# A change to a kernel

A Trainium2 kernel in raw Bass. Each change is traced through the code before it is run; then its result is given, and at the end why.

## The inputs

From the reference program:

~~~python
D_MODEL = 1024
BATCH = 1
SEQ = 256
DEPTH = 1
D_MIX = 2 * D_MODEL
ML_HEADS = 4
ML_DV = D_MODEL // ML_HEADS
ML_DQK = ML_DV // 2
ML_QK = ML_HEADS * ML_DQK
ML_WIDTH = ML_HEADS * ML_DV
SSM_WIDTH = D_MIX - ML_WIDTH
SSM_HEADDIM = 64
SSM_HEADS = SSM_WIDTH // SSM_HEADDIM
SSM_GROUPS = 4
SSM_STATE = 128
SSM_CONV_DIM = SSM_WIDTH + 2 * SSM_GROUPS * SSM_STATE
CONV_K = 5
CHUNK = 128
N_EXPERTS = 64
TOP_K = 8
N_EXPERT_GROUPS = 8
TOPK_GROUPS = 4
D_EXPERT = D_MODEL // 4
ROUTED_SCALE = 2.5
MOE_BLOCK = 512
LN_EPS = 1e-5
RMS_EPS = 1e-5
ALPHA = (2 * DEPTH) ** 0.25
BETA = (8 * DEPTH) ** -0.25
IN_SIZES = (ML_QK, ML_QK, ML_WIDTH, ML_WIDTH, 2 * ML_HEADS, 2 * ML_HEADS, SSM_WIDTH, SSM_CONV_DIM, 2 * SSM_HEADS)
IN_SCALES = (D_MODEL ** -0.5,) * 8 + (0.1 * D_MODEL ** -0.5,)
IN_SPLITS = tuple(int(s) for s in np.cumsum(IN_SIZES)[:-1])
D_IN_PROJ = sum(IN_SIZES)
kernel_name = 'hymba_mlstm_mamba2_moe_encoder_block'
~~~

The reference program's inputs, by name, type and shape:

~~~text
x: float32 [1, 256, 1024]
w_in: float32 [1, 1024, 6192]
ml_i_bias: float32 [1, 8]
ml_f_bias: float32 [1, 8]
ml_norm_w: float32 [1, 1024]
conv_w: float32 [1, 5, 2048]
conv_b: float32 [1, 2048]
dt_bias: float32 [1, 32]
a_log: float32 [1, 32]
d_skip: float32 [1, 16]
ssm_norm_w: float32 [1, 1024]
w_out: float32 [1, 2048, 1024]
ln1_g: float32 [1, 1024]
ln1_b: float32 [1, 1024]
w_router: float32 [1, 1024, 64]
router_bias: float32 [1, 64]
w_exp_gate: float32 [1, 64, 1024, 256]
w_exp_up: float32 [1, 64, 1024, 256]
w_exp_down: float32 [1, 64, 256, 1024]
w_sh_gate: float32 [1, 1024, 256]
w_sh_up: float32 [1, 1024, 256]
w_sh_down: float32 [1, 256, 1024]
ln2_g: float32 [1, 1024]
ln2_b: float32 [1, 1024]
~~~

## The kernel

This version passes the check below. Parts that the changes do not touch are left out, as marked.

~~~python
from contextlib import ExitStack
import concourse.bass as bass
from concourse import mybir
F32 = mybir.dt.float32
F32R = mybir.dt.float32r
BF16 = mybir.dt.bfloat16
I32 = mybir.dt.int32
ALU = mybir.AluOpType
ACT = mybir.ActivationFunctionType
AX_X = mybir.AxisListType.X
P = 128
D = 1024
S = 256
T = S // P
KD = D // P
H = 4
DV = D // H
# ... lines 18 to 25 left out
E = 64
# ... lines 27 to 33 left out
R = P // 2
# ... lines 35 to 40 left out
KIB = 256
O_RING = 0
O_XT = 72 * KIB
O_XPAD = 80 * KIB
O_XBC = O_XPAD + CT * (S + 4)
O_V = O_XBC + CT * S
O_QK = O_V + T * H * (DV + 1)
# ... lines 48 to 57 left out
O_ROWS = O_MORE + 8 * KIB
# ... lines 59 to 72 left out
M = P // 2
STATIC = 8
STATIC_B = STATIC // 2
STATIC_AT = (0, 1, 3, 4)
BETWEEN = 2
PER = 3
RJ = 8
LOOP0 = 5
EXTRA = 0
NARROW = 68
NJ = 144
PARTS = 3
PLACES = 22
PAIRED_FROM = 6
WHOLE_FROM = 10
# ... lines 88 to 96 stand in the diff
    ctx = ExitStack()
    with ctx:
        def sem(name):
            return ctx.enter_context(nc.semaphore(name))
        def small(name, shape, dt=F32):
            return ctx.enter_context(nc.sbuf_tensor(name, shape, dt))
        arena = ctx.enter_context(nc.sbuf_tensor("arena", [P, O_END], F32))
# ... lines 104 to 107 left out
        def at(off, *dims, rows=P):
            n = 1
            for d in dims:
                n *= d
            v = arena[0:rows, off:off + n]
            if len(dims) == 2:
                v = v.rearrange("p (a b) -> p a b", a=dims[0])
            elif len(dims) == 3:
                v = v.rearrange("p (a b c) -> p a b c", a=dims[0], b=dims[1])
            return v
        apart = small("apart", [P, UNIT])
        bank = [ctx.enter_context(nc.psum_tensor(f"bank{i}", [P, 512], F32)) for i in range(8)]
# ... lines 120 to 139 left out
        rows = [at(o, 2, 4, S) for o in (O_RING + 64 * KIB, O_XBC)]
# ... lines 141 to 151 left out
        col_d = at(O_ROWS, S, rows=R)
        col_o = at(O_ROWS + S, S, rows=R)
        row_t = at(O_ROWS + 2 * S, S, rows=R)
        tmp = [at(O_W + i * S, S, rows=R) for i in range(16)]
        g_z, g_nz, g_u, g_w, g_r, g_s, g_s2, g_p, g_sp, g_dec, g_cum, g_x, g_it, g_m, g_tr, g_zero = tmp
        wgi = at(O_HML, KD, 2 * R)
# ... lines 158 to 167 stand in the diff
        o_pk += 5 * NJ
        gateT = at(o_pk, S, rows=E)
        o_pk += S
        def packed(name, off, *dims):
            return nc.alloc_sbuf_tensor_at(name, [P, *dims], BF16, offset=arena_at + 4 * off)
# ... lines 173 to 179 stand in the diff
        gate = at(O_QK, T, E)
        rk = at(O_QK + 128, T, E)
        score = at(O_QK + 256, T, E)
        choice = at(O_QK + 384, E)
        cand = at(O_QK + 448, E)
        top8 = at(O_QK + 512, EG, 8)
        marked = at(O_QK + 576, E)
        grp = at(O_QK + 768, EG + TOPG)
        grp_marked = at(O_QK + 784, EG + TOPG)
        rkJ = at(O_QK + 896, T, NJ)
        gateJ = at(O_QK + 896 + T * NJ, T, NJ)
        onehotT = [rounded(f"onehotT{i}", O_QK + 896 + 2 * T * NJ + i * 256, T, P) for i in range(2)]
        h_part = [nc.alloc_sbuf_tensor_at(f"h_part{i}", [P, T, D], BF16,
# ... lines 193 to 195 left out
        onehotb = [nc.alloc_sbuf_tensor_at(f"onehotb{i}", [P, T, P], BF16, offset=arena_at + 4 * (o_mo + i * P))
# ... lines 197 to 205 left out
        iota = at(O_ROWS + 512, M)
        gcol = at(O_ROWS + 576, 1)
        eid = nc.alloc_sbuf_tensor_at("eid", [P, NJ], I32, offset=arena_at + 4 * (O_ROWS + 592))
        ident = small("ident", [P, P])
        identb = small("identb", [P, P], BF16)
        negm = small("negm", [P, 2, P], BF16)
        nidentb = negm[:, 0, :]
# ... lines 213 to 226 left out
        selb = small("selb", [P, T, E], BF16)
        before = small("before", [P, P], BF16)
        onesb = small("onesb", [P, P], BF16)
# ... lines 230 to 235 left out
        s_vec = sem("s_vec")
# ... lines 237 to 247 left out
        free = [sem(f"free{i}") for i in range(PLACES)]
# ... lines 249 to 254 left out
        jobs_ready = sem("jobs_ready")
# ... lines 256 to 289 left out
        consts_ready = sem("consts_ready")
# ... lines 291 to 306 left out
        h_part2 = sem("h_part2")
        sh_gu = sem("sh_gu")
        sel_bf = sem("sel_bf")
        rank_ready = sem("rank_ready")
        gate_parts = sem("gate_parts")
        s_pool = sem("s_pool")
        onehot_ready = sem("onehot_ready")
        gather_ready = sem("gather_ready")
# ... lines 315 to 326 left out
        moe_first = sem("moe_first")
        yhi_ready = sem("yhi_ready")
        ylo_ready = sem("ylo_ready")
# ... lines 330 to 335 stand in the diff
        DOWN = slice(KD * 512, KD * 512 + 2 * D)
        CPAIR, VSTEP, OSTEP, ZSTEP = 1, 13, 17, 21
        ZROWS = ((ZSTEP, ZSTEP + 1), (ZSTEP + 2,), (ZSTEP + 3,), ())
# ... lines 339 to 342 left out
        SRC = {(d, t): [b for b, (bd, _, bt, _) in enumerate(BLOCKS) if (bd, bt) == (d, t)]
               for d in range(2) for t in range(T)}
        FIRST_B = STATIC_B + PER * LOOP0 + EXTRA // 2 + T
        TURN_B = 2 * PER
# ... lines 347 to 362 left out
        def shared(b, turn):
            return b - SHARED_B if turn is None and SHARED_B <= b < SHARED_B + T else None
# ... lines 365 to 374 left out
        def closes(b, turn):
            return turn is not None and b == TURN_B - 1
        def flushes(b, turn):
            return closes(b, turn) or (turn is None and b == FIRST_B - 1)
        def width(b, turn):
            if turn is None and b < FIRST_B:
                return BATCHES[b][1]
            return TURN[(b if turn is not None else b - FIRST_B) % TURN_B][1]
        def loads_of(b, turn):
            w = width(b, turn)
            if shared(b, turn):
# ... lines 386 to 394 stand in the diff
        def take(turn, b, whole):
            nonlocal c
            for i, third in enumerate(whole):
                at_c = c % PLACES
                if i == 0 or at_c == len(PLACE_AT) or PLACE_AT[at_c] != PLACE_AT[at_c - 1] + UNIT:
                    first = at_c
                    signals[first] += 1
# ... lines 402 to 407 stand in the diff
            order[True, b] = []
        static_loads = [(b, whole) for b in STATIC_AT for whole in loads_of(b, None)]
        for b, whole in static_loads[:PLACES]:
            take(None, b, whole)
        for whole in loads_of(BETWEEN, None):
            take(None, BETWEEN, whole)
        c = 2 * PLACES
        for b, whole in static_loads[PLACES:]:
            take(None, b, whole)
        for b in range(STATIC_AT[-1] + 1, FIRST_B):
            for whole in loads_of(b, None):
                take(None, b, whole)
        before_turns = [fills[:], signals[:]]
        for b in range(TURN_B):
# ... lines 422 to 430 stand in the diff
            i, n, _, _ = spot[turn is None, b, part, q]
            return n if turn is None else turn * turn_fills[i] + n
        def signal(b, turn, part, q):
            return full[spot[turn is None, b, part, q][2]]
        def landed(b, turn, part, q):
            _, _, i, n = spot[turn is None, b, part, q]
# ... lines 437 to 440 left out
        assert all(home(TURN_B - 1, 0, part, q) not in (LN2_AT, RESULT) for part in range(PARTS) for q in range(LAST))
        block = ctx.enter_context(nc.Block())
        @block.sync
        def _(sp):
# ... lines 445 to 449 left out
            for u in range(1, UNITS):
                if u == 2:
                    sp.dma_start(ident[:], a["ident"]).then_inc(s_ident, 16)
# ... lines 453 to 468 left out
            def third(e, part):
                src = a["we"][e] if isinstance(e, int) else a["we"][bass.ds(e, 1)].rearrange("o p n -> (o p) n")
                return src[:, part * UNIT:(part + 1) * UNIT]
            def load_first(c):
                s, part, q = c // 6, c % 6 // 2, c % 2
                b = STATIC_AT[s]
                i = home(b, None, part, q)
                if uses(b, None, part, q):
                    sp.wait_ge(free[i], uses(b, None, part, q))
                sp.dma_start(place[i], third(2 * s + q, part)).then_inc(signal(b, None, part, q), 16)
            def load_batch(b, turn):
                w = width(b, turn)
                jobs = {}
                for whole in order[turn is None, b]:
# ... lines 483 to 491 stand in the diff
                            c = column(b, turn) + q
                            sp.reg_load(number[q], eid[0:1, c:c + 1] if turn is None else eid[0:1, bass.ds(c, 1)])
                            jobs[q] = sp.snap(number[q], min_val=0, max_val=E - 1)
                        src = a["we"][bass.ds(jobs[q], 1)].rearrange("o p n -> (o p) n")
                    i = home(b, turn, part, q)
# ... lines 497 to 500 left out
                for part in (1, 2):
                    for half in range(2):
                        c = slice(half * D, (half + 1) * D)
                        for q in range(w):
                            i = home(b, turn, part, q)
                            dst, src = place[i][:, c], third(jobs[q], part)[:, c]
                            if half == 0:
                                sp.wait_ge(free[i], uses(b, turn, part, q))
# ... lines 509 to 547 left out
            sp.wait_ge(h_part2, 2 * T)
# ... lines 549 to 560 left out
            sp.wait_ge(free[LN2_AT], n_turns * turn_fills[LN2_AT] + before_turns[0][LN2_AT])
            sp.dma_start(place[LN2_AT], a["ln"][:, 2 * D:4 * D].to_broadcast([P, 2 * D])).then_inc(s_ln2, 16)
# ... lines 563 to 568 left out
        def _(pool):
# ... lines 570 to 572 left out
            nc.gpsimd.memset(onesb[:], 1.0).then_inc(pads_ready, 1)
            pool.wait_ge(proj_ready, 2)
            pool.dma_start(identb[:], a["ident"]).then_inc(s_mask, 16)
            pool.dma_start(negm[:], a["negm"]).then_inc(s_mask, 16)
            pool.dma_start(chan[:], a["chan"]).then_inc(s_vec, 16)
            pool.dma_start(rbias[:], a["rbias"].to_broadcast([P, E])).then_inc(s_vec, 16)
            pool.dma_start(nrm, a["nrm"].to_broadcast([P, D])).then_inc(s_vec, 16)
            pool.dma_start(before[:], a["before"]).then_inc(s_vec, 16)
# ... lines 581 to 597 left out
            nc.gpsimd.memset(ones, 1.0).then_inc(consts_ready, 1)
# ... lines 599 to 607 left out
            nc.gpsimd.tensor_scalar(nidentb, identb[:], -1.0, None, ALU.mult).then_inc(consts_ready, 1)
            pool.wait_ge(ssm_ready, G)
            pool.dma_start(at(O_XPAD, 2 * D), a["ln"][:, 0:2 * D].to_broadcast([P, 2 * D])).then_inc(s_late, 16)
# ... lines 611 to 616 left out
            nc.gpsimd.iota(iota, [[1, M]], base=1, channel_multiplier=0,
                           allow_small_or_imprecise_dtypes=True).then_inc(consts_ready, 1)
            halves = [slice(0, 512), slice(512, D)]
            for half in range(2):
                c = halves[half]
                pool.wait_ge(h_part0, 1 + half)
                nc.gpsimd.tensor_tensor(h_rest[:, c], h[:, 0, c], h_part[0][:, 0, c], ALU.subtract).then_inc(h_rest0, 1)
            for half in range(2):
                c = halves[half]
                pool.wait_ge(h_part1, 1 + half)
                nc.gpsimd.tensor_tensor(h_part[2][:, 0, c], h_rest[:, c], h_part[1][:, 0, c], ALU.subtract
                                        ).then_inc(h_part2, 1)
            pool.wait_ge(var_ready, 3)
            pool.dma_start(pk, a["pk"]).then_inc(s_pk, 16)
            pool_chain = [0]
            def pool_link(ins):
                ins.then_inc(s_pool, 1)
# ... lines 634 to 650 left out
        def _(pe):
# ... lines 652 to 754 left out
            for g in range(G):
# ... lines 756 to 766 left out
                for c in range(2):
                    ps = bank[6 + g % 2][:, c * S:(c + 1) * S]
                    for d, s, first, last in ((0, 0, True, False), (0, 1, False, False),
                                              (1, 0, False, False), (1, 1, False, True)):
                        for i in range(2):
                            j = 2 * c + i
                            rows_i = slice(i * HP, (i + 1) * HP)
                            if d == s:
                                to = ps[rows_i, :].rearrange("p (u t) -> p u t", u=T)
                                mv_w = both[d][:, :, j, :]
                            else:
                                to = ps[rows_i, s * P:(s + 1) * P]
                                mv_w = wf[2 if d == 0 else 3][:, j, :]
                            col = (4 * g + j) * HP
                            mm = nc.tensor.matmul(to, xdt[:, d, s, col:col + HP], mv_w, start=first, stop=last,
                                                  skip_group_check=True)
# ... lines 783 to 812 left out
            for k in range(SPLIT_K):
# ... lines 814 to 817 left out
                if k == SQUARES_AFTER:
                    pe.wait_ge(consts_ready, 1)
# ... lines 820 to 838 left out
            def logits(t):
# ... lines 840 to 843 left out
                for k in range(KD):
                    if k % 4 == 0:
                        pe.wait_ge(misc_evac, M_H + 2 * t + k // 4 + 1)
                    mm = nc.tensor.matmul(bank[6][:, t * E:(t + 1) * E], hT[:, k, t * P:(t + 1) * P],
                                          wr[:, k, :], start=(k == 0), stop=(k == KD - 1))
# ... lines 849 to 887 stand in the diff
                        nc.tensor.matmul(bank[4 + 2 * t + half][:, :], identb[:],
                                         h_part[i][:, t, half * 512:(half + 1) * 512],
                                         start=False, stop=False, skip_group_check=True)
            def token_tables():
                pe.wait_ge(rk_ready, 1)
                for t in range(T):
                    mm = nc.tensor.transpose(bank[3][0:E, t * P:(t + 1) * P], rk[:, t, :], ident[:])
                mm.then_inc(tokT_ready, 1)
            def token_gates():
                pe.wait_ge(gates_done, T)
                pe.wait_ge(tokT_read, 1)
                for t in range(T):
                    mm = nc.tensor.transpose(bank[3][0:E, S + t * P:S + (t + 1) * P], gate[:, t, :], ident[:])
# ... lines 901 to 908 stand in the diff
                pe.wait_ge(tokT_read, 1)
                for t in range(T):
                    c = bank[4][:, t * NJ:(t + 1) * NJ]
                    nc.tensor.matmul(c, rkT[0:E, t * P:(t + 1) * P], chosen_b[0:E, :], start=True, stop=False)
                    nc.tensor.matmul(c, onesb[0:E, :], shift_b[0:E, :], start=False, stop=True)
                mm = nc.tensor.matmul(bank[4][0:1, T * NJ:(T + 1) * NJ], number_b[0:E, 0:1], chosen_b[0:E, :],
                                      start=True, stop=True)
                mm.then_inc(rank_table, 1)
            def gate_tables():
                pe.wait_ge(tokT_read, 2)
                pe.wait_ge(chosen_ready, 1)
                for t in range(T):
# ... lines 921 to 935 stand in the diff
                    for i in range(3):
                        mm = nc.tensor.matmul(bank[1 + half][:, (k % 4) * P:(k % 4 + 1) * P],
                                              h_part[i][:, t, k * P:(k + 1) * P], identb[:],
                                              start=(i == 0), stop=(i == 2))
                mm.then_inc(gather_ready, 1)
            def scatter(t, v, halves=(0, 1), first=False):
                for part in (y_hi, y_lo):
                    for half in halves:
                        mm = nc.tensor.matmul(bank[4 + 2 * t + half][:, :], onehotT[v][:, t, :],
# ... lines 945 to 956 stand in the diff
                first = turn is None and b == 0
                t_all = shared(b, turn)
                scatters = not first and shared(b - 1, turn) is None
# ... lines 960 to 962 left out
                at_q = [[home(b, turn, part, q) for q in range(w)] for part in range(PARTS)]
                rows = [slice(q * m, (q + 1) * m) for q in range(w)]
                def gather_next():
                    t_next = shared(b + 1, turn)
                    if t_next is None:
                        pe.wait_ge(onehot_ready, routed(b + 1, turn) + 1)
# ... lines 969 to 980 left out
                if not first:
                    gather_next()
                    pe.wait_ge(hidden_ready, p)
                for k in range(KD):
# ... lines 985 to 987 left out
                    elif c == 0 or (k == 6 and closes(b, turn)):
                        for q in range(w):
                            pe.wait_ge(signal(b, turn, part, q), landed(b, turn, part, q))
# ... lines 991 to 996 stand in the diff
                    for q in range(w):
                        mm = nc.tensor.matmul(bank[0][rows[q], :], hc[v][:, k, rows[q]],
                                              place[at_q[part][q]][:, c:c + 512],
                                              start=(k == 0), stop=(k == KD - 1))
                        if k % 4 == 3 and t_all != 0:
                            mm.then_inc(free[at_q[part][q]], 1)
                    if k == 4 and t_all is None:
                        if not first:
                            pe.wait_ge(gathered, p * 2 + 3)
                        for t in range(T):
                            nc.tensor.matmul(bank[1][:, t * P:(t + 1) * P], onehotb[v][:, t, :], identb[:],
# ... lines 1008 to 1055 left out
                def down(ps, c, n, last=False):
                    for f in range(2):
                        for q in range(w):
                            to, by = down_columns(ps, at_q[2][q], f, c, n)
                            mm = nc.tensor.matmul(to[rows[q]], phhT[:, f, rows[q]], by, start=(f == 0), stop=(f == 1))
                            if last and f == 1:
                                mm.then_inc(free[at_q[2][q]], 1)
                    return mm
                if t_all is not None:
                    for half in range(2):
                        for f in range(2):
                            to, by = down_columns(bank[4 + 2 * t_all + half], at_q[2][0], f, half * 512, 512)
                            mm = nc.tensor.matmul(to, phhT[:, f, :], by, start=False, stop=False,
                                                  skip_group_check=True)
                    if t_all != 0:
                        mm.then_inc(free[at_q[2][0]], 1)
# ... lines 1072 to 1095 left out
            for piece in range(2):
                if piece:
                    pe.wait_ge(ylo_ready, n_turns * (2 * TURN_B) + 2 * (FIRST_B - T))
# ... lines 1099 to 1107 left out
        def _(act):
# ... lines 1109 to 1199 left out
            def roots(c, count):
                act.wait_ge(var_ready, count)
                nc.scalar.activation(vv[:, 1, c], vv[:, 0, c], ACT.Sqrt)
                nc.scalar.activation(vv[:, 2, c], vv[:, 0, c], ACT.Copy, scale=-0.5).then_inc(sqrt_done, 1)
# ... lines 1204 to 1207 left out
            H1 = [slice(0, 512), slice(512, D)]
            def first_part_of(t, c, count):
                act.wait_ge(h_ready, count)
                nc.scalar.activation(h_part[0][:, t, c], h[:, t, c], ACT.Copy).then_inc(h_part0, 1)
            def second_part_of(t, c, count):
                act.wait_ge(h_rest0, count)
                nc.scalar.activation(h_part[1][:, t, c], h_rest[:, c], ACT.Copy).then_inc(h_part1, 1)
            roots(slice(0, 1), 2)
            for half in range(2):
                first_part_of(0, H1[half], 1 + half)
            for half in range(2):
                second_part_of(0, H1[half], 1 + half)
            h_copy(0)
            roots(slice(1, 2), 3)
            route_score(0)
            h_copy(1)
            for half in range(2):
                first_part_of(1, H1[half], 3 + half)
            route_score(1)
# ... lines 1227 to 1233 stand in the diff
                nc.scalar.activation(hc[v][:, 4 * half:4 * half + 4, :],
                                     bank[1 + half][:, :].rearrange("p (k c) -> p k c", k=4), ACT.Copy
                                     ).then_inc(gathered, 1)
# ... lines 1237 to 1239 left out
            nc.scalar.activation(rkT[0:E, :], bank[3][0:E, 0:S], ACT.Copy).then_inc(tokT_read, 1)
            act.wait_ge(tokT_ready, 2)
            nc.scalar.activation(gateT, bank[3][0:E, S:2 * S], ACT.Copy).then_inc(tokT_read, 1)
            def expert_batch(b, turn, v):
# ... lines 1244 to 1246 left out
                first = turn is None and b == 0
# ... lines 1248 to 1252 left out
                else:
                    act.wait_ge(free[home(b, turn, 1, q)], uses(b, turn, 1, q) + 1)
# ... lines 1255 to 1266 left out
                nc.scalar.activation(y_hi[:, 0:512], bank[2][:, :], ACT.Copy).then_inc(yhi_ready, 1)
                if closes(b, turn):
                    act.wait_ge(down_piece, turn + 1)
                    nc.scalar.activation(y_hi[:, 512:768], bank[0][:, 0:256], ACT.Copy).then_inc(yhi_piece, 1)
                act.wait_ge(free[home(b, turn, 2, q)], uses(b, turn, 2, q) + 1)
                if closes(b, turn):
                    nc.scalar.activation(y_hi[:, 768:D], bank[3][:, 0:256], ACT.Copy).then_inc(yhi_ready, 1)
                else:
                    nc.scalar.activation(y_hi[:, 512:D], bank[3][:, :], ACT.Copy).then_inc(yhi_ready, 1)
# ... lines 1276 to 1283 left out
        def _(dve):
            V = nc.vector
            chain = [0]
            def link(ins):
                ins.then_inc(s_dve, 1)
# ... lines 1289 to 1335 left out
            def conv(c):
                link(V.tensor_scalar(xbc[:, c, :], xpad[:, c, 0:S], convw[:, c, 0:1], convb[:, c:c + 1],
                                     ALU.mult, ALU.add))
                for k in range(1, TAPS):
                    ins = V.scalar_tensor_tensor(out=xbc[:, c, :], in0=xpad[:, c, k:k + S],
# ... lines 1341 to 1344 left out
                ins.then_inc(conv_done, 1)
# ... lines 1346 to 1386 left out
            dve.wait_ge(s_vec, 64)
# ... lines 1388 to 1394 left out
            for t in range(T):
                for hd in range(H):
                    for d in range(2):
# ... lines 1398 to 1404 left out
                        if d == 0:
                            ins = V.tensor_scalar(dst, ps[:, 0:DV], dcol[:, 1:2], None, ALU.mult)
                        else:
                            ins = V.scalar_tensor_tensor(out=dst, in0=ps[:, 0:DV], scalar=dcol[:, 1:2], in1=dst,
                                                         op0=ALU.mult, op1=ALU.add)
                        ins.then_inc(ml_read, 1)
# ... lines 1411 to 1421 left out
            def ssm_out(g):
                dve.wait_ge(ssm_ready, g + 1)
                for c in range(2 * g, 2 * g + 2):
                    v = xbc[:, KD + c, :]
                    ins = V.scalar_tensor_tensor(out=v, in0=v, scalar=chan[:, c:c + 1],
                                                 in1=bank[6 + g % 2][:, c % 2 * S:(c % 2 + 1) * S],
                                                 op0=ALU.mult, op1=ALU.add)
                ins.then_inc(ssm_read, 1)
# ... lines 1430 to 1439 left out
            for i in range(8):
                ins = V.bn_stats(stat[:, i, :], hml[:, i // H, (i % H) * DV:(i % H + 1) * DV])
            link(ins)
            for i in range(8):
                ins = V.bn_aggr(mv[:, i, :], stat[:, i, :])
# ... lines 1445 to 1470 left out
            for m in range(2):
# ... lines 1472 to 1478 left out
                for g in range(2 * m, 2 * m + 2):
                    for c in range(2 * g, 2 * g + 2):
                        v = xbc[:, KD + c, :]
                        ins = V.scalar_tensor_tensor(out=v, in0=v, scalar=chan[:, KD + c:KD + c + 1],
                                                     in1=inv_s[m][:, g % 2 * S:(g % 2 + 1) * S],
                                                     op0=ALU.mult, op1=ALU.mult)
                    ins.then_inc(y_ssm, 1)
# ... lines 1486 to 1491 left out
            def layer_norm():
                for t in range(T):
# ... lines 1494 to 1505 left out
                    for half in range(2):
                        c = slice(half * 512, (half + 1) * 512)
                        V.scalar_tensor_tensor(out=h[:, t, c], in0=h[:, t, c], scalar=vv[:, 3, t:t + 1],
# ... lines 1509 to 1520 stand in the diff
                link(V.match_replace(grp_marked, gt8[:], grp, BIG))
                link(V.tensor_scalar(gsc[:, 1, :], grp_marked[:, 0:EG], BIG, -BIG, ALU.is_lt, ALU.mult))
                link(V.tensor_tensor(cand.rearrange("p (g e) -> p g e", g=EG),
                                     choice.rearrange("p (g e) -> p g e", g=EG),
                                     gsc[:, 1, :].unsqueeze(2).to_broadcast([P, EG, 8]), ALU.add))
                link(V.max(gt8[:], cand))
                link(V.match_replace(marked, gt8[:], cand, BIG))
                V.tensor_scalar(selb[:, t, :], marked, BIG, None, ALU.is_ge).then_inc(sel_bf, 1)
# ... lines 1529 to 1541 stand in the diff
                m = P // w
                V.tensor_tensor(onehotb[v][:, :, :].rearrange("p t (e m) -> p t e m", e=w),
# ... lines 1544 to 1551 stand in the diff
                pc[:, i:i + 1] for i in range(10, 18)]
# ... lines 1553 to 1564 stand in the diff
            V.scalar_tensor_tensor(out=narrow_off, in0=wide, scalar=-float(M), in1=first_rank, op0=ALU.mult, op1=ALU.add)
            dve.wait_ge(prefix_ready, 1)
            V.tensor_copy(pre, bank[6][0:E, 264:268]).then_inc(prefix_read, 1)
            dve.wait_ge(prefix_read, 1)
            link(V.tensor_scalar(scrap, pk[:, 10:16], pre[:, 2:3], None, ALU.is_lt, ALU.add, accum_out=turns[:, 0:1]))
            link(V.tensor_scalar(scrap, pk[:, 16:22], pre[:, 3:4], None, ALU.is_lt, ALU.add, accum_out=turns[:, 1:2]))
# ... lines 1571 to 1590 left out
            V.tensor_copy(eid[0:1, :], bank[4][0:1, T * NJ:(T + 1) * NJ]).then_inc(eid_ready, 1)
            V.tensor_copy(rkJ, bank[4][:, 0:T * NJ].rearrange("p (t q) -> p t q", t=T)).then_inc(table_ready, 1)
            dve.wait_ge(table_ready, 1)
            def expert_batch(b, turn, v):
# ... lines 1595 to 1624 left out
                rest_of_y(slice(0, 512), bank[2][:, :]).then_inc(ylo_ready, 1)
                if closes(b, turn):
# ... lines 1627 to 1630 left out
                    rest_of_y(slice(512, 768), bank[0][:, 0:256]).then_inc(ylo_piece, 1)
                dve.wait_ge(yhi_ready, n * 2 + 2)
                if closes(b, turn):
                    rest_of_y(slice(768, D), bank[3][:, 0:256]).then_inc(ylo_ready, 1)
                else:
                    rest_of_y(slice(512, D), bank[3][:, :]).then_inc(ylo_ready, 1)
# ... lines 1637 to 1642 left out
            for t in range(T):
                dve.wait_ge(moe_ready, t + 1)
                ins = V.bn_stats(stat[:, 2 * t + 1, :], bank[5 + 2 * t][:, :])
            link(ins)
            for t in range(T):
                ins = V.bn_aggr(mv[:, t, :], stat[:, 2 * t:2 * t + 2, :].rearrange("p a b -> p (a b)"))
# ... lines 1649 to 1651 left out
            def centre(t):
                for half in range(2):
                    c = slice(half * 512, (half + 1) * 512)
                    ins = V.scalar_tensor_tensor(out=ytmp[:, t, c], in0=bank[4 + 2 * t + half][:, :],
# ... lines 1656 to 1669 left out
def layout(**v):
# ... lines 1671 to 1676 left out
    rows = lambda m: m.reshape(-1, P, m.shape[1]).transpose(1, 0, 2)
# ... lines 1678 to 1707 left out
    out["wo"] = rows(v["w_out"][0]).reshape(P, 2 * KD * D)
    def expert(gate, up, down):
        n = gate.shape[0]
        gu = np.concatenate([gate.reshape(n, KD, P, 1, FE), up.reshape(n, KD, P, 1, FE)], 3)
        dn = down.reshape(n, 2, P, 4, 256).transpose(0, 2, 3, 1, 4)
        first = dn[:, :, 0:2].transpose(0, 1, 3, 2, 4)
        return np.concatenate([gu.transpose(0, 2, 1, 3, 4).reshape(n, P, KD * 512), first.reshape(n, P, D),
                               dn[:, :, 2:4].reshape(n, P, D)], 2)
    out["ws"] = expert(v["w_sh_gate"], v["w_sh_up"], v["w_sh_down"])[0]
    out["we"] = expert(v["w_exp_gate"][0], v["w_exp_up"][0], v["w_exp_down"][0])
# ... lines 1718 to 1724 stand in the diff
    out["rbias"] = v["router_bias"]
# ... lines 1726 to 1732 stand in the diff
    pk[:, 6:10] = M * np.arange(4)
# ... lines 1734 to 1740 stand in the diff
    import concourse.bacc as _bacc
    from concourse import mybir as _mybir
    from concourse.bass_utils import run_bass_kernel_spmd as _run
# ... lines 1744 to 1746 left out
    for name, arr in layout(**inputs).items():
        arrays[f"in_{name}_dram"] = arr
        args[name] = nc.dram_tensor(f"in_{name}_dram", arr.shape, _mybir.dt.from_np(arr.dtype),
# ... lines 1750 to 1754 left out
~~~

## The check

Each version is built for the chip and then run in the instruction-level simulator with its race detector on. The run must end, and the outputs must be finite and agree with the reference within bounds. A version can fail by a data race, a semaphore race, a deadlock, NaN or inf, wrong values, a read of memory that it has not written, or a refusal by the build. The simulator fills memory that was never written with NaN and refuses most reads of bytes that still belong to an earlier tile.

## Change 1, to the kernel above

~~~diff
--- before.py
+++ after.py
@@ -88,9 +88,8 @@
 SHARED_B = 10
 SQUARES_AFTER = 1
 SPLIT_K = 10
-TABLES_K = 2
-PREFIX_K = 2
-ROUTE_PE = (6, 1, 3)
+TABLES_K = 3
+ROUTE_PE = 6
 LAST = 4
 NPK = 24
 def build(nc, a, out):
@@ -158,10 +157,11 @@
         convw = at(O_CW, CT, TAPS)
         wr = at(O_ROWS, KD, E)
         o_pk = O_ST
-        pk = at(o_pk, NPK + 2 * NJ, rows=E)
+        pk = at(o_pk, NPK + 2 * NJ + 2 * E, rows=E)
         pk_iota = pk[:, NPK:NPK + NJ]
-        pk_steps = pk[:, NPK + NJ:]
-        o_pk += NPK + 2 * NJ
+        pk_steps = pk[:, NPK + NJ:NPK + 2 * NJ]
+        pk_ahead, pk_all = [pk[:, NPK + 2 * NJ + i * E:NPK + 2 * NJ + (i + 1) * E] for i in range(2)]
+        o_pk += NPK + 2 * NJ + 2 * E
         pc = at(o_pk, 32, rows=E)
         o_pk += 32
         dist, inside, chosen, wide_m, narrow_m = [at(o_pk + i * NJ, NJ, rows=E) for i in range(5)]
@@ -173,7 +173,6 @@
         rkT = packed("rkT", o_pk, S)
         chosen_b = packed("chosen_b", o_pk + S // 2, NJ)
         shift_b = packed("shift_b", o_pk + S // 2 + NJ // 2, NJ)
-        jobs_b = packed("jobs_b", o_pk + S // 2 + NJ, 2)
         number_b = packed("number_b", o_pk + S // 2 + NJ + 8, 2)
         y_hi = rounded("y_hi", O_ST, D)
         y_lo = rounded("y_lo", O_ST + D, D)
@@ -330,6 +329,7 @@
         moe_ready = sem("moe_ready")
         out_ready = [sem(f"out_ready{t}") for t in range(T)]
         s_dve = sem("s_dve")
+        first_hot = sem("first_hot")
         STORES = ((slice(0, D),), (slice(0, 512), slice(512, D)))
         ML_BANK = [bank[i] for i in (6, 7, 4, 5)]
         GU = slice(0, KD * 512)
@@ -386,9 +386,10 @@
                 return []
             if closes(b, turn) or (turn is None and b < PAIRED_FROM):
                 return [[(part, q)] for part in range(PARTS) for q in range(w)]
-            if turn is not None or b < WHOLE_FROM:
+            if turn is None and b < WHOLE_FROM:
                 return [[(0, q), (1, q)] for q in range(w)] + [[(2, q)] for q in range(w)]
             return [[(part, q) for part in range(PARTS)] for q in range(w)]
+        given_back, user = {}, {}
         spot, order = {}, {}
         fills, signals = [0] * PLACES, [0] * PLACES
         c = 0
@@ -402,6 +403,9 @@
                     order[turn is None, b].append([])
                 order[turn is None, b][-1].append(third)
                 spot[(turn is None, b) + third] = (at_c, fills[at_c], first, signals[first])
+                given_back[(turn is None, b) + third] = user.get(at_c, (-1, -1))
+                last = b + (shared(b, turn) == 0) + (0 if turn is None else FIRST_B)
+                user[at_c] = (last, third[0])
                 fills[at_c] += 1
                 c += 1
         for b in range(FIRST_B):
@@ -422,9 +426,19 @@
             order[False, b] = []
             for whole in loads_of(b, 0):
                 take(0, b, whole)
+        for b in range(TURN_B):
+            for load in order[False, b]:
+                for third in load:
+                    at_c = spot[(False, b) + third][0]
+                    given_back[(None, b) + third] = user[at_c]
+                    user[at_c] = (b + FIRST_B + TURN_B, third[0])
         for part in range(PARTS):
             spot[True, SHARED_B + 1, part, 0] = spot[True, SHARED_B, part, 0]
         turn_fills, turn_signals = [[n - m for n, m in zip(x, y)] for x, y in zip((fills, signals), before_turns)]
+        def waits_for(b, turn, parts, q):
+            if turn is None:
+                return [max(parts, key=lambda p: given_back[True, b, p, q])]
+            return sorted({max(parts, key=lambda p: given_back[at, b, p, q]) for at in (False, None)})
         def home(b, turn, part, q):
             return spot[turn is None, b, part, q][0]
         def uses(b, turn, part, q):
@@ -483,9 +497,8 @@
                     (part, q), n = whole[0], len(whole)
                     if closes(b, turn) and part > 0:
                         break
-                    for p, _ in whole[::-1]:
-                        if turn is not None or uses(b, turn, p, q):
-                            sp.wait_ge(free[home(b, turn, p, q)], uses(b, turn, p, q))
+                    for p in waits_for(b, turn, [p for p, _ in whole], q):
+                        sp.wait_ge(free[home(b, turn, p, q)], uses(b, turn, p, q))
                     src = a["ws"]
                     if shared(b, turn) is None:
                         if q not in jobs:
@@ -849,39 +862,53 @@
                 mm.then_inc(logit_ready, 1)
             def idle_front(count):
                 for i in range(count):
-                    nc.tensor.matmul(bank[7][:, :], identb[:], h_part[0][:, 0, 0:512], start=True, stop=True)
+                    nc.tensor.matmul(bank[0][:, :], identb[:], h_part[0][:, 0, 0:512], start=True, stop=True)
             transposes(0)
             logits(0)
             pe.wait_ge(h_part0, 1)
-            idle_front(ROUTE_PE[0])
+            idle_front(ROUTE_PE)
             transposes(1)
             logits(1)
+            def ranks(t):
+                pe.wait_ge(sel_bf, t + 1)
+                to = bank[7][:, 0:E] if t == 0 else bank[3][:, 0:E]
+                for i in range(t + 1):
+                    mm = nc.tensor.matmul(to, (before if i == t else onesb)[:], selb[:, i, :],
+                                          start=(i == 0), stop=(i == t))
+                mm.then_inc(rank_ready, 1)
+            def gather_of(t, half):
+                for k in range(4 * half, 4 * half + 4):
+                    for i in range(3):
+                        mm = nc.tensor.matmul(bank[1 + half][:, (k % 4) * P:(k % 4 + 1) * P],
+                                              h_part[i][:, t, k * P:(k + 1) * P], onehotb[0][:, t, :],
+                                              start=(t == 0 and i == 0), stop=(t == T - 1 and i == 2),
+                                              skip_group_check=True)
+                return mm
             pe.wait_ge(consts_ready, 2)
+            pe.wait_ge(s_vec, 64)
             for half in range(2):
                 c = slice(half * 512, (half + 1) * 512)
                 pe.wait_ge(h_part0, T + half + 1)
-                nc.tensor.matmul(bank[half][:, :], ident[:], h[:, 1, c], start=True, stop=False)
-                nc.tensor.matmul(bank[half][:, :], nidentb, h_part[0][:, 1, c], start=False, stop=True
+                nc.tensor.matmul(bank[4 + half][:, :], ident[:], h[:, 1, c], start=True, stop=False)
+                nc.tensor.matmul(bank[4 + half][:, :], nidentb, h_part[0][:, 1, c], start=False, stop=True
                                  ).then_inc(rest_ready, 1)
+                if half == 0:
+                    ranks(0)
+            pe.wait_ge(h_part2, T)
             for half in range(2):
                 c = slice(half * 512, (half + 1) * 512)
-                if half == 1:
-                    idle_front(ROUTE_PE[1])
                 pe.wait_ge(h_part1, T + half + 1)
-                nc.tensor.matmul(bank[half][:, :], nidentb, h_part[1][:, 1, c], start=False, stop=True,
+                nc.tensor.matmul(bank[4 + half][:, :], nidentb, h_part[1][:, 1, c], start=False, stop=True,
                                  skip_group_check=True).then_inc(rest_ready, 1)
-            pe.wait_ge(s_vec, 64)
-            for t in range(T):
-                pe.wait_ge(sel_bf, t + 1)
-            for t in range(T):
-                for i in range(t + 1):
-                    mm = nc.tensor.matmul(bank[3][:, 128 + t * E:128 + (t + 1) * E], (before if i == t else onesb)[:],
-                                          selb[:, i, :], start=(i == 0), stop=(i == t))
-            mm.then_inc(rank_ready, 1)
+                if half == 0:
+                    pe.wait_ge(first_hot, 1)
+                    gather_of(0, 0)
+            ranks(1)
             for i in range(T):
                 mm = nc.tensor.matmul(bank[6][0:E, 256:257], selb[:, i, :], onesb[:, 0:1],
                                       start=(i == 0), stop=(i == T - 1))
             mm.then_inc(rank_ready, 1)
+            gather_of(0, 1)
             def residual(t):
                 for half in range(2):
                     for i in range(3):
@@ -901,8 +928,8 @@
                 mm.then_inc(tokT_ready, 1)
             def prefixes():
                 pe.wait_ge(jobs_ready, 1)
-                nc.tensor.matmul(bank[6][0:E, 264:266], before[0:E, 0:E], jobs_b[0:E, :], start=True, stop=True)
-                nc.tensor.matmul(bank[6][0:E, 266:268], onesb[0:E, 0:E], jobs_b[0:E, :], start=True,
+                nc.tensor.matmul(bank[6][0:E, 264:266], pk_ahead, pc[:, 1:3], start=True, stop=True)
+                nc.tensor.matmul(bank[6][0:E, 266:268], pk_all, pc[:, 1:3], start=True,
                                  stop=True).then_inc(prefix_ready, 1)
             def job_tables():
                 pe.wait_ge(perm_ready, 1)
@@ -921,15 +948,13 @@
                     mm = nc.tensor.matmul(bank[5][:, t * NJ:(t + 1) * NJ], gateT[:, t * P:(t + 1) * P], chosen,
                                           start=True, stop=True)
                 mm.then_inc(rank_table, 1)
-            def gather(v, half, within=None):
+            def gather(v, half):
                 for k in range(4 * half, 4 * half + 4):
                     for t in range(T):
                         for i in range(3):
                             mm = nc.tensor.matmul(bank[1 + half][:, (k % 4) * P:(k % 4 + 1) * P],
                                                   h_part[i][:, t, k * P:(k + 1) * P], onehotb[v][:, t, :],
                                                   start=(t == 0 and i == 0), stop=(t == T - 1 and i == 2))
-                    if k == within:
-                        prefixes()
                 mm.then_inc(gather_ready, 1)
             def gather_all(t, half):
                 for k in range(4 * half, 4 * half + 4):
@@ -945,12 +970,11 @@
                                               part[:, half * 512:(half + 1) * 512],
                                               start=(first and part is y_hi), stop=False, skip_group_check=True)
                 return mm
-            idle_front(ROUTE_PE[2])
             pe.wait_ge(h_part2, 2 * T)
             pe.wait_ge(onehot_ready, 1)
-            gather(0, 0, within=PREFIX_K)
-            gather(0, 1)
-            token_tables()
+            for half in range(2):
+                gather_of(1, half).then_inc(gather_ready, 1)
+            prefixes()
             def batch(b, turn, v):
                 p = b if turn is None else turn * TURN_B + (FIRST_B + b)
                 n = routed(b, turn)
@@ -991,6 +1015,8 @@
                     if c == 0:
                         if first:
                             pe.wait_ge(gathered, part + 1)
+                    if first and k == TABLES_K - 1:
+                        token_tables()
                     if first and k == TABLES_K:
                         job_tables()
                         token_gates()
@@ -1227,7 +1253,7 @@
             for i in range(2):
                 for half in range(2):
                     act.wait_ge(rest_ready, 2 * i + half + 1)
-                    nc.scalar.activation(h_part[1 + i][:, 1, H1[half]], bank[half][:, :], ACT.Copy
+                    nc.scalar.activation(h_part[1 + i][:, 1, H1[half]], bank[4 + half][:, :], ACT.Copy
                                          ).then_inc(h_part2 if i else h_part1, 1)
             def gather_copy(n, v, half):
                 act.wait_ge(gather_ready, n)
@@ -1509,12 +1535,20 @@
                                                in1=ln1[:, 1, c], op0=ALU.mult, op1=ALU.add).then_inc(h_ready, 1)
             dve.wait_ge(s_late, 32)
             layer_norm()
+            def first_one_hot(t, marked_rank):
+                dve.wait_ge(rank_ready, t + 1)
+                return V.scalar_tensor_tensor(out=onehotb[0][:, t, :].rearrange("p (e m) -> p e m", e=2),
+                                              in0=marked_rank.unsqueeze(2).to_broadcast([P, 2, M]), scalar=-255.0,
+                                              in1=iota[:, 0:M].unsqueeze(1).to_broadcast([P, 2, M]),
+                                              op0=ALU.add, op1=ALU.is_equal)
             def top_k(t):
                 dve.wait_ge(score_ready, t + 1)
                 link(V.tensor_tensor(choice, score[:, t, :], rbias[:], ALU.add))
                 for g in range(EG):
                     ins = V.max(top8[:, g, :], choice[:, g * 8:(g + 1) * 8])
                 link(ins)
+                if t == 1:
+                    first_one_hot(0, bank[7][:, 0:2]).then_inc(first_hot, 1)
                 link(V.tensor_tensor(grp[:, 0:EG], top8[:, :, 0], top8[:, :, 1], ALU.add))
                 link(V.max(gt8[:], grp[:, 0:EG]))
                 link(V.memset(gt8[:, TOPG:], -BIG))
@@ -1529,13 +1563,14 @@
                 link(V.scalar_tensor_tensor(out=gate[:, t, :], in0=marked, scalar=BIG, in1=score[:, t, :],
                                             op0=ALU.is_ge, op1=ALU.mult, accum_out=need[:, 0, t:t + 1]))
             dve.wait_ge(s_vec, 64)
+            dve.wait_ge(consts_ready, 3)
             V.memset(grp[:, EG:], -BIG)
             for t in range(T):
                 top_k(t)
-            dve.wait_ge(rank_ready, 1)
+            first_one_hot(1, bank[3][:, 0:2]).then_inc(onehot_ready, 1)
             for t in range(T):
-                ins = V.scalar_tensor_tensor(out=rk[:, t, :], in0=bank[3][:, 128 + t * E:128 + (t + 1) * E],
-                                             scalar=1.0, in1=selb[:, t, :], op0=ALU.add, op1=ALU.mult)
+                ins = V.scalar_tensor_tensor(out=rk[:, t, :], in0=(bank[3] if t else bank[7])[:, 0:E],
+                                             scalar=-255.0, in1=selb[:, t, :], op0=ALU.add, op1=ALU.mult)
             ins.then_inc(rk_ready, 1)
             dve.wait_ge(rk_ready, 1)
             def one_hot(p, v, w, table, cols):
@@ -1544,8 +1579,6 @@
                                 iota[:, 0:m].unsqueeze(1).unsqueeze(1).to_broadcast([P, T, w, m]),
                                 table[:, :, cols].unsqueeze(3).to_broadcast([P, T, w, m]),
                                 ALU.is_equal).then_inc(onehot_ready, 1)
-            dve.wait_ge(consts_ready, 3)
-            one_hot(0, 0, 2, rk, slice(0, 2))
             first_rank, expert = pk[:, 0:1], pk[:, 1:2]
             count, jobs, pre, turns = pc[:, 0:1], pc[:, 1:3], pc[:, 3:7], pc[:, 7:10]
             n_narrow, pre_narrow, first_wide, over, past, narrow_at, narrow_off, held = [
@@ -1553,12 +1586,11 @@
             end_wide, shift_at = pc[:, 18:19], pc[:, 19:20]
             scrap = pc[:, 20:26]
             dve.wait_ge(s_pk, 16)
-            dve.wait_ge(rank_ready, 2)
+            dve.wait_ge(rank_ready, 3)
             link(V.tensor_scalar(count, bank[6][0:E, 256:257], first_rank, 0.0, ALU.add, ALU.max))
             link(V.tensor_scalar(scrap[:, 0:4], pk[:, 2:6], count, None, ALU.is_lt, ALU.add, accum_out=jobs[:, 0:1]))
             link(V.tensor_scalar(scrap[:, 0:4], pk[:, 6:10], count, None, ALU.is_lt, ALU.add, accum_out=jobs[:, 1:2]))
-            V.tensor_copy(number_b[0:E, 0:1], expert)
-            V.tensor_copy(jobs_b[0:E, :], jobs).then_inc(jobs_ready, 1)
+            V.tensor_copy(number_b[0:E, 0:1], expert).then_inc(jobs_ready, 1)
             wide, every = jobs[:, 0:1], jobs[:, 1:2]
             V.reciprocal(need[:, 1, :], need[:, 0, :]).then_inc(need_ready, 1)
             V.tensor_scalar(n_narrow, every, wide, None, ALU.subtract)
@@ -1718,7 +1750,7 @@
     out["ident"] = np.eye(P, dtype=f)
     s, t = np.arange(P)[:, None], np.arange(P)[None, :]
     out["negm"] = np.stack([np.where(s <= t, 0, NEG), np.where(s >= t, 0, NEG)], 1).astype(f)
-    out["before"] = (s < t).astype(f)
+    out["before"] = (s < t) + 256 * np.eye(P, dtype=f)
     out["convw"] = v["conv_w"][0][:, xbc_order].reshape(TAPS, CT, P).transpose(2, 1, 0).reshape(P, CT * TAPS)
     out["convb"] = v["conv_b"][0][xbc_order].reshape(CT, P).T
     out["chan"] = np.concatenate([m.reshape(KD, P).T for m in (np.repeat(v["d_skip"], HP), v["ssm_norm_w"])], 1)
@@ -1726,7 +1758,7 @@
     out["nrm"] = v["ml_norm_w"]
     out["ln"] = np.concatenate([v["ln1_g"], v["ln1_b"], v["ln2_g"], v["ln2_b"]], 1)
     out["wr"] = rows(v["w_router"][0])
-    pk = np.zeros((E, NPK + 2 * NJ), f)
+    pk = np.zeros((E, NPK + 2 * NJ + 2 * E), f)
     pk[:STATIC, 0] = -M
     pk[:, 1] = np.arange(E)
     pk[:, 2:6] = M // 2 + M * np.arange(4)
@@ -1734,7 +1766,9 @@
     pk[:, 10:16] = 4 * LOOP0 + EXTRA + 8 * np.arange(6)
     pk[:, 16:22] = 8 * LOOP0 + EXTRA + 16 * np.arange(6)
     pk[:, NPK:NPK + NJ] = np.arange(NJ)
-    pk[:, NPK + NJ:] = -M * np.arange(NJ)
+    pk[:, NPK + NJ:NPK + 2 * NJ] = -M * np.arange(NJ)
+    pk[:, NPK + 2 * NJ:NPK + 2 * NJ + E] = (s < t)[:E, :E]
+    pk[:, NPK + 2 * NJ + E:] = 1
     out["pk"] = pk
     return {n: np.ascontiguousarray(out[n]) for n in NAMES}
 def kernel(**inputs):
~~~

### Trace

1. Hunks in order.
- Constants: `TABLES_K = 3`, `ROUTE_PE = 6`; `PREFIX_K` goes.
- `pk` grows by `2 * E` = 128 columns, with `pk_ahead` and `pk_all`; `jobs_b` goes.
- Semaphore `first_hot` is added.
- `loads_of`: turn batches except the closing one now load thirds as triples.
- `given_back`, `user`, `waits_for`: one `free` wait per load in place of one per third.
- PE front: idle matmuls move to bank 0, the rest-of-h partials to banks 4 and 5, the rank of chunk 0 to bank 7 and of chunk 1 to bank 3. `gather_of` splits the first gather (banks 1, 2) by chunk.
- `prefixes` uses fp32 `pk_ahead`/`pk_all` against `pc[:, 1:3]`, and `token_tables` moves to k = 2 of batch 0.
- ACT reads `bank[4 + half]`.
- DVE: `first_one_hot`, `rk` with scalar -255, `rank_ready` waits of 1, 2 and 3, and `jobs_ready` on the `number_b` copy.
- Host: `before` gains 256 on its diagonal, and `pk` gains its tables.

2. Rank arithmetic. `ranks(0)` gives, per token and expert, earlier selections + 256·selected. A selected token of rank r gives r + 256, and -255 makes r + 1, which matches `iota` from 1. An unselected token has a count of at most 255, so it gives at most 0, and `iota` never equals 0. `rk` becomes (r + 1)·sel, as before. 256 is exact in bf16. Closed by `scalar=-255.0` in both places.

3. Does anything else still need `before` as a pure triangle? `prefixes` did; it now uses `pk_ahead`, filled by `(s < t)[:E, :E]`. Operands are [64, 64] and [64, 2] fp32 starting at partition 0, so they are legal. DVE waits for `s_pk` at 16, links both `jobs` writes, then raises `jobs_ready`; PE waits for it. This orders both the DMA and the jobs.

4. Space from `O_ST`: pk 24 + 288 + 128 = 440, pc to 472, five tables to 1192, gateT to 1448, rkT to 1576, chosen_b to 1648, shift_b to 1720, number_b at 1728. `y_hi` and `y_lo` already span 2048 there. Nothing printed overflows. They overwrite the tables only after batch 0's down products, and PE issues the tables earlier in that batch.

5. `rank_ready`: `ranks(0)` makes 1, `ranks(1)` makes 2, the count matmul makes 3. `first_one_hot(0)` waits for 1, `first_one_hot(1)` for 2, the count reader for 3. All increments come from PE, in order.

6. Is there a cycle? PE waits for `first_hot` after rest products that ACT can take. DVE raises `first_hot` inside `top_k(1)`, which needs score 1, produced from `logits(1)` issued earlier, and rank 1. `ranks(0)` needs `sel_bf` 1, from `top_k(0)`. The later `ranks(1)` needs `sel_bf` 2, which comes after `first_hot`. No cycle in the printed waits.

7. `first_one_hot` operands: one PSUM input (`bank[7][:, 0:2]` broadcast to [P, 2, 64]), one SBUF input `iota`, bf16 output to SBUF. `dve.wait_ge(consts_ready, 3)` now precedes `top_k`. Legal and ordered.

8. `gather_of` and PSUM bits. The old `gather` ran all six products of one k before the next k, so each 128-column group closed before another `start`. The new one runs all four k of chunk 0, and chunk 1 later, with `start=(t == 0 and i == 0)`. By hand for `gather_of(0, 0)` in bank 1:
- k = 0, i = 0: start; bits of columns 0:128 set; i = 1, 2 add.
- k = 1, i = 0: start into 128:256. The Trainium skill's PSUM page states that a first matmul clears the written-bits over the whole 2 KiB bank on the quadrants written, not just over its own columns. Bits 0:128 are now clear; the data stay.
- k = 2 and k = 3 repeat it. At the end only 384:512 have their bits set.

9. Does something restore the bits before chunk 1? Between them PE issues rest products to banks 4 and 5, ranks to bank 3, the count to bank 6, and half 1 to bank 2. None targets bank 1. Then `gather_of(1, 0)`: t = 1 gives start False for all i. k = 0, i = 0 meets clear bits, so it overwrites 0:128; i = 1, 2 then add. Likewise k = 1 and k = 2. Only k = 3 accumulates both chunks.
Bank 2 goes the same way: k = 4, 5, 6 lose chunk 0 and k = 7 keeps it. `skip_group_check=True` changes no bit.

10. Effect: `gather_copy` moves banks 1 and 2 to `hc`. For batch 0 (experts 0 and 1, up to 64 rows each), rows whose token lies in chunk 0 should be that token's h. Chunk 1's one-hot has zeros in those rows, so the overwrite stores zeros in six of eight k blocks. The hidden units, and so the expert outputs, of those tokens are finite but wrong. Chunk 0 ranks come first, so the lowest rows of both experts are hit on any input.

11. `waits_for`: is the latest-freed third the only one that matters? PE completes in order, so a larger (batch, part) covers smaller ones. The key omits q, and `max` returns the first of equals. Static loads are part-major (`c % 6 // 2`, `c % 2`): places 14 and 15 hold part 1, q = 0 and q = 1 of batch 3. If a pair load for a batch from 6 to 9 lands there, it waits only for `free[14]`, while place 15 is given back by the next matmul. That would be a one-matmul window, an unordered DMA write against a PE read. The widths in `BATCHES` and the tail of `PLACE_AT` are left out, so which pair meets it cannot be fixed; even widths make such an alignment likely.

12. Without the old guard a `wait_ge(free, 0)` would be met at once.

13. Weighing. The lost chunk 0 sum in batch 0 is fixed by program order and holds on every schedule. The equal-key wait is a possible race behind unseen tables, and it would be reported earlier if met. The forecast is finite wrong values from the split accumulation groups, with the race as second candidate.

Verdict before the run: it gives wrong values (chance of passing: 9 in 100).

### Result

The version failed with a data race.

~~~text
RaceCondition: Single-core race (core 0)
WRITE(arena) without proper synchronization with prior op READ(arena) which is PE instruction #1056, but this WRITE is only synchronized with PE instructions through #1055. The current op is SDMA packets on HWDGE queue of SP (qSPDynamicHW) engines 0,1,2,3,4,5,6,7,8,9,10,11,12,13,14,15 (#88 on engine 0).
Prior Instruction I-2537 :  PE Matmult out=[dt.float32@bank0_set+32768:[[512, 64], [1, 512]]] in=[dt.float32@arena_set+42568:[[54088, 128], [1, 512]], dt.float32@arena_set+30720:[[54088, 128], [1, 64]]] start_tensor_calc=False stop_tensor_calc=True tile_size=(128, 64) tile_position=(0, 64)  update:S[free15]++1
Current Instruction I-351 :  SP DMACopy out=[dt.float32@arena_set+38984:[[54088, 128], [1, 4096]], R64[SP_bcreg0_lo:SP_bcreg0_hi]] in=[dt.float32@in_we_dram_set:R[SP_tmp_349][[6144, 128], [1, 4096]], R64[SP_bcreg0_lo:SP_bcreg0_hi]] queue=qSPDynamicHW mode=Copy oob_is_err=True cce_op=AluOpType.bypass single_packet=False ant_dge_precooked=True  update:S[full14]+=16
~~~

## Trying a fix

Step 11 found this: the load signalled by `full14` spans places 14 and 15, yet is ordered only through PE #1055, while #1056, updating `free15`, reads place 15. The key needs q. Steps 8 to 10's hidden gather fault is mended too: one start per bank.

~~~diff
--- before.py
+++ after.py
@@ -406,5 +406,5 @@
                 given_back[(turn is None, b) + third] = user.get(at_c, (-1, -1))
                 last = b + (shared(b, turn) == 0) + (0 if turn is None else FIRST_B)
-                user[at_c] = (last, third[0])
+                user[at_c] = (last, *third)
                 fills[at_c] += 1
                 c += 1
@@ -432,5 +432,5 @@
                     at_c = spot[(False, b) + third][0]
                     given_back[(None, b) + third] = user[at_c]
-                    user[at_c] = (b + FIRST_B + TURN_B, third[0])
+                    user[at_c] = (b + FIRST_B + TURN_B, *third)
         for part in range(PARTS):
             spot[True, SHARED_B + 1, part, 0] = spot[True, SHARED_B, part, 0]
@@ -882,5 +882,5 @@
                         mm = nc.tensor.matmul(bank[1 + half][:, (k % 4) * P:(k % 4 + 1) * P],
                                               h_part[i][:, t, k * P:(k + 1) * P], onehotb[0][:, t, :],
-                                              start=(t == 0 and i == 0), stop=(t == T - 1 and i == 2),
+                                              start=(t == 0 and i == 0 and k % 4 == 0), stop=(t == T - 1 and i == 2),
                                               skip_group_check=True)
                 return mm
~~~

With q in the key, the pair waits for `free[15]`, whose matmul follows the one that frees place 14. No wait is added, so no cycle should appear. In `gather_of`, the single start clears the bank; later column groups overwrite once and then add both chunks. The remaining risk is a release order in left-out lines that differs from batch, part, q, or a value fault behind the race. Chance of passing: 82 in 100.

The patched version passed the check.

The run confirms that both mends together pass; the patched version was not run on a chip. The patch cures the race: SP now waits for the later matmul. Neither hunk was tested alone, so the gather fault behind the race is not proven by a run. "No wait is added" is not settled: `waits_for` collects its choices in a set, so a turn load can get two waits where ties gave one.

## Why change 1 failed

One wait may stand for several readers only if it is met after the last of them. By the printed loops the key (batch, part, q) picks that one; the calls of `down` that release part 2 stand in left-out lines, so for them only the passing run speaks. In-order matmul completion, which the Trainium skill states on its page "TensorE: Matmul & The Clock Gate", covers the earlier ones. Before the change, `for p, _ in whole[::-1]` covered every third. The old `gather` finished both chunks of one k before the next start, so no clear fell inside an open sum.

On a chip nothing orders the pair, but the window is one matmul against roughly 0.6 µs of HWDGE first-byte latency, so damage is unclear.

The trace in hindsight. Step 13 went wrong. Step 11 had the whole fault but stopped at "which pair meets it cannot be fixed", and step 13 ranked it second while granting that a race "would be reported earlier if met".

Given the widths in `BATCHES`, which stand in left-out lines, the printed `take` calls allow a count. The static loads restart at c = 44 and fill places 0 and 1, batch 5, of width 4, takes 2 to 13, and batch 6's first pair takes 14 and 15.

Steps 8 and 9 describe a genuine second fault by the code and the bank rule. The patched version does not have it: it adds `k % 4 == 0`. Step 10's "on any input" overreaches, since it needs a chunk 0 token routed to expert 0 or 1. Two details are also off. Step 1's one `free` wait per load holds only where `turn is None`, since `waits_for` can give a turn load two. In step 9, of the rest products only the one to bank 5 comes between the two chunks in bank 1; its conclusion stands.

To carry over. When several waits are folded into one by picking the latest reader, check that the pick is always the reader issued last, and run the place allocation until two readers tie for the latest key in one load. A race found that way ranks above wrong values that only the final comparison would show.
